# A change to a kernel

A Trainium2 kernel in Tile. Each change is traced through the code before it is run; then its result is given, and at the end why.

## The reference

~~~python
import math
import jax, jax.numpy as jnp
from jax import lax
import numpy as np
D_MODEL = 1024
BATCH = 1
SEQ = 2048
DEPTH = 1
MEM_LEN = 256
ATT_WIDTH = D_MODEL // 2
HEAD_DIM = 64
N_ATT_HEADS = ATT_WIDTH // HEAD_DIM
CONV_WIDTH = D_MODEL - ATT_WIDTH
CONV_K = 3
DILATED_PATTERNS = ((128, 1), (512, 4), (2048, 16))
N_MEM_HEADS = 4
MEM_HEAD_DIM = D_MODEL // N_MEM_HEADS
D_FF = 4 * D_MODEL
NORM_EPS = 1e-6
NEG_INF = -1e30
IN_COLS = 3 * ATT_WIDTH + 3 * CONV_WIDTH
kernel_name = "hybrid_dilated_attn_shortconv_block"
def rms_norm(x, g):
    xf = x.astype(jnp.float32)
    y = xf * lax.rsqrt(jnp.mean(xf * xf, axis=-1, keepdims=True) + NORM_EPS)
    return (y * g.astype(jnp.float32)).astype(x.dtype)
def dilated_window_attention(q, k, v, window, dilation):
    b, s, h, e = q.shape
    steps = window // dilation
    span = steps * dilation
    s_pad = -(-s // span) * span
    nb = s_pad // span
    pad = ((0, 0), (0, s_pad - s), (0, 0), (0, 0))
    def blocks(t):
        return jnp.pad(t, pad).reshape(b, nb, steps, dilation, h, e)
    def with_prev(t):
        prev = jnp.pad(t, ((0, 0), (1, 0), (0, 0), (0, 0), (0, 0), (0, 0)))[:, :-1]
        return jnp.concatenate([prev, t], axis=2)
    qb = blocks(q)
    kk = with_prev(blocks(k))
    vv = with_prev(blocks(v))
    scale = 1.0 / math.sqrt(e)
    scores = jnp.einsum('bnqrhe,bnkrhe->bnrhqk', qb, kk).astype(jnp.float32) * scale
    i = jnp.arange(steps)[:, None]
    j = jnp.arange(2 * steps)[None, :]
    band = (j >= i) & (j <= i + steps)
    has_prev = (jnp.arange(nb) > 0)[:, None, None]
    valid = band[None] & (has_prev | (j[None] >= steps))
    scores = jnp.where(valid[None, :, None, None], scores, NEG_INF)
    lse = jax.nn.logsumexp(scores, axis=-1)
    p = jnp.exp(scores - lse[..., None]).astype(v.dtype)
    o = jnp.einsum('bnrhqk,bnkrhe->bnqrhe', p, vv)
    o = o.reshape(b, s_pad, h, e)[:, :s]
    lse = jnp.transpose(lse, (0, 1, 4, 2, 3)).reshape(b, s_pad, h)[:, :s]
    return o, lse
def short_gated_conv(bg, cg, xc, conv_w):
    u = cg * xc
    up = jnp.pad(u, ((0, 0), (CONV_K - 1, 0), (0, 0)))
    s = u.shape[1]
    conv = sum(up[:, tap:tap + s] * conv_w[tap] for tap in range(CONV_K))
    return bg * conv
def hybrid_mixer(h, w_in, conv_w, g_attn_out, g_conv_out, w_out):
    b, s, _ = h.shape
    proj = h @ w_in
    q, k, v, bg, cg, xc = jnp.split(proj, 6, axis=-1)
    q = q.reshape(b, s, N_ATT_HEADS, HEAD_DIM)
    k = k.reshape(b, s, N_ATT_HEADS, HEAD_DIM)
    v = v.reshape(b, s, N_ATT_HEADS, HEAD_DIM)
    outs, lses = [], []
    for window, dilation in DILATED_PATTERNS:
        o, lse = dilated_window_attention(q, k, v, window, dilation)
        outs.append(o)
        lses.append(lse)
    mix_w = jax.nn.softmax(jnp.stack(lses, axis=0), axis=0)
    attn = jnp.einsum('pbsh,pbshe->bshe', mix_w, jnp.stack(outs, axis=0).astype(jnp.float32))
    attn = attn.astype(h.dtype).reshape(b, s, ATT_WIDTH)
    conv = short_gated_conv(bg, cg, xc, conv_w)
    merged = jnp.concatenate([rms_norm(attn, g_attn_out), rms_norm(conv, g_conv_out)], axis=-1)
    return merged @ w_out
def memory_cross_attention(h, mem_n, w_q_mem, w_kv_mem, w_o_mem):
    b, s, _ = h.shape
    q = (h @ w_q_mem).reshape(b, s, N_MEM_HEADS, MEM_HEAD_DIM)
    kv = mem_n @ w_kv_mem
    k, v = jnp.split(kv, 2, axis=-1)
    k = k.reshape(b, MEM_LEN, N_MEM_HEADS, MEM_HEAD_DIM)
    v = v.reshape(b, MEM_LEN, N_MEM_HEADS, MEM_HEAD_DIM)
    scores = jnp.einsum('bshe,bmhe->bhsm', q, k).astype(jnp.float32) / math.sqrt(MEM_HEAD_DIM)
    p = jax.nn.softmax(scores, axis=-1).astype(v.dtype)
    o = jnp.einsum('bhsm,bmhe->bshe', p, v).reshape(b, s, D_MODEL)
    return o @ w_o_mem
def squared_relu_mlp(h, w_up, w_down):
    a = jax.nn.relu(h @ w_up)
    return (a * a) @ w_down
def setup_inputs(seed: int = 0) -> dict:
    key = jax.random.key(seed)
    ks = jax.random.split(key, 17)
    f32 = jnp.float32
    def dense(k, fan_in, shape, gain=1.0):
        return jax.random.normal(k, shape, f32) * (gain * fan_in ** -0.5)
    def gain(k, n):
        return 1.0 + 0.02 * jax.random.normal(k, (n,), f32)
    return {
        "x": jax.random.normal(ks[0], (BATCH, SEQ, D_MODEL), f32),
        "mem": jax.random.normal(ks[1], (BATCH, MEM_LEN, D_MODEL), f32),
        "g_mix": gain(ks[2], D_MODEL),
        "w_in": dense(ks[3], D_MODEL, (D_MODEL, IN_COLS)),
        "conv_w": dense(ks[4], CONV_K, (CONV_K, CONV_WIDTH)),
        "g_attn_out": gain(ks[5], ATT_WIDTH),
        "g_conv_out": gain(ks[6], CONV_WIDTH),
        "w_out": dense(ks[7], D_MODEL, (D_MODEL, D_MODEL), 0.5),
        "g_xattn": gain(ks[8], D_MODEL),
        "g_mem": gain(ks[9], D_MODEL),
        "w_q_mem": dense(ks[10], D_MODEL, (D_MODEL, D_MODEL)),
        "w_kv_mem": dense(ks[11], D_MODEL, (D_MODEL, 2 * D_MODEL)),
        "w_o_mem": dense(ks[12], D_MODEL, (D_MODEL, D_MODEL), 0.5),
        "g_mlp": gain(ks[13], D_MODEL),
        "w_up": dense(ks[14], D_MODEL, (D_MODEL, D_FF)),
        "w_down": dense(ks[15], D_FF, (D_FF, D_MODEL), 0.5),
        "g_final": gain(ks[16], D_MODEL),
    }
def reference(x, mem, g_mix, w_in, conv_w, g_attn_out, g_conv_out, w_out,
              g_xattn, g_mem, w_q_mem, w_kv_mem, w_o_mem,
              g_mlp, w_up, w_down, g_final):
    for _ in range(DEPTH):
        x = x + hybrid_mixer(rms_norm(x, g_mix), w_in, conv_w, g_attn_out, g_conv_out, w_out)
        x = x + memory_cross_attention(rms_norm(x, g_xattn), rms_norm(mem, g_mem),
                                       w_q_mem, w_kv_mem, w_o_mem)
        x = x + squared_relu_mlp(rms_norm(x, g_mlp), w_up, w_down)
    return rms_norm(x, g_final)
_drawn_inputs = setup_inputs
def setup_inputs(seed=0):
    import zlib
    import numpy as np
    out = dict(_drawn_inputs(seed))
    spreads = {}
    factors = {'g_mix': 3.424,
     'g_attn_out': 8.0,
     'g_conv_out': 8.0,
     'g_xattn': 8.0,
     'g_mem': 8.0,
     'g_mlp': 4.941,
     'g_final': 2.866}
    for name, (base, spread) in spreads.items():
        noise = np.random.default_rng([zlib.crc32(name.encode()), seed]).standard_normal(out[name].shape)
        drawn = base * np.exp(spread * noise) if base else spread * noise
        out[name] = __import__('jax').numpy.asarray(drawn.astype(out[name].dtype))
    for name, factor in factors.items():
        out[name] = (out[name] * factor).astype(out[name].dtype)
    return out
~~~

## The kernel

This version passes the check below. Parts that the changes do not touch are left out, as marked.

~~~python
import concourse.bass as bass
from concourse import mybir
F32 = mybir.dt.float32
F32R = mybir.dt.float32r
AF = mybir.ActivationFunctionType
OP = mybir.AluOpType
AX = mybir.AxisListType
PSUM = bass.MemoryType.PSUM
T, D, FF, J = 2048, 1024, 4096, 256
KC = D // 128
NTB = T // 512
HT = 1024
EPS = 1e-6
NEG = -1e30
NPAGE, NW, NS = 20, 6, 10
def f(ap):
    return ap.bitcast(F32)
class Later:
    def __init__(self):
        self.t, self.n, self.todo = 0, 0, []
    def at(self, d, fn, *args):
        self.todo.append((self.t + d, self.n, fn, args))
        self.n += 1
    def tick(self):
        self.t += 1
        due = sorted(x for x in self.todo if x[0] <= self.t)
        self.todo = [x for x in self.todo if x[0] > self.t]
        for _, _, fn, args in due:
            fn(*args)
    def flush(self):
        while self.todo:
            self.tick()
def body(tc, a, out):
    with tc.manual_schedule():
        _body(tc, a, out)
def _body(tc, a, out):
    nc = tc.nc
    pe, dve, act, pool, sp = nc.tensor, nc.vector, nc.scalar, nc.gpsimd, nc.sync
    cp = tc.alloc_tile_pool(name="const", bufs=1)
    dp = tc.alloc_tile_pool(name="dram", bufs=1, space=bass.MemoryType.DRAM)
    mp = tc.alloc_tile_pool(name="main", bufs=1)
    pp = tc.alloc_tile_pool(name="psum", bufs=1, space=PSUM)
    lt = Later()
    later, tick = lt.at, lt.tick
    def page(shape, dt=F32):
        return mp.tile(shape, dt, name="pg", tag="pg", bufs=NPAGE)
    def w4(shape, dt=F32):
        return mp.tile(shape, dt, name="w4", tag="w4", bufs=NW)
    def s2(shape, dt=F32):
        return mp.tile(shape, dt, name="s2", tag="s2", bufs=NS)
    def bank(shape=(128, 512)):
        return pp.tile(list(shape), F32, name="ps", tag="ps", bufs=8)
    def const(name, shape):
        t = cp.tile(shape, F32, name=name)
        sp.dma_start(t, a[name])
        return t
    vd = dp.tile([3, T, 512], F32, name="vd")
    qkd = dp.tile([4, 4, 128, T], F32, name="qkd")
    bgd = dp.tile([NTB, 128, 4, 512], F32, name="bgd")
    ud = dp.tile([2, 128, 4, 512], F32, name="ud")
    cvd = dp.tile([4, 128, T], F32, name="cvd")
    atd = dp.tile([4, 128, T], F32, name="atd")
    x1d = dp.tile([KC, 128, T], F32, name="x1d")
    aqd = dp.tile([2, 2, 128, 4, 512], F32, name="aqd")
    wbd = dp.tile([2, 2, 128, 4, 512], F32, name="wbd")
    ptd = dp.tile([2, 2, 2, 128, 4, 512], F32, name="ptd")
    x2d = dp.tile([KC, 128, T], F32, name="x2d")
    memd = dp.tile([128, KC, J], F32, name="memd")
    mzd = dp.tile([4, 2, 3, 2, T], F32, name="mzd")
    btd = dp.tile([4, 3, 2, T], F32, name="btd")
    def split(hi, lo, src, eng=None):
        act.activation(hi, src, AF.Copy)
        (eng or dve).tensor_tensor(lo, src, f(hi), OP.subtract)
    def mm3(ps, items):
        n = len(items)
        for i, (wh, wl, xh, xl) in enumerate(items):
            pe.matmul(ps, wh, xh, start=i == 0, stop=False)
            pe.matmul(ps, wh, xl, start=False, stop=False)
            pe.matmul(ps, wl, xh, start=False, stop=i == n - 1)
    def rsqrt(dst, src, n, width):
        tmp = cp.tile([128, 32], F32, name="tmp", bufs=2)
        ms, s, r, t = (tmp[:, i * n:(i + 1) * n] for i in range(4))
        dve.tensor_scalar(ms, src, 1.0 / width, EPS, OP.mult, OP.add)
        act.activation(s, ms, AF.Sqrt)
        dve.reciprocal(r, s)
        dve.tensor_tensor(t, r, r, OP.mult)
        dve.tensor_tensor(t, t, ms, OP.mult)
        dve.tensor_scalar(t, t, -0.5, 1.5, OP.mult, OP.add)
        dve.tensor_tensor(dst, r, t, OP.mult)
    def rows(acc, to=None):
        n = acc.shape[1] // 128
        if to is None:
            to = cp.tile([128, 4], F32, name="rsum", bufs=3)[:, :n]
        tp = bank()[:, :n * 128]
        for j in range(n):
            pe.transpose(tp[:, j * 128:j * 128 + 128], acc[:, j * 128:j * 128 + 128], ident)
        dve.tensor_reduce(to, tp.rearrange("p (j c) -> p j c", c=128), op=OP.add, axis=AX.X)
        return to
    def rows_pe(acc):
        st = bank()
        n = acc.shape[1] // 128
        for j in range(n):
            pe.matmul(st[:, j:j + 1], acc[:, j * 128:j * 128 + 128], ones, start=True, stop=True)
        return st[:, :n]
    def bcast(r):
        rb = bank()
        n = r.shape[1]
        for j in range(n):
            pe.transpose(rb[:, j * 128:j * 128 + 128], r[:, j:j + 1].to_broadcast([128, 128]), ident)
        return rb[:, :n * 128]
    def rvec():
        return cp.tile([128, 8], F32, name="rvec", bufs=4)
    def addsq(acc, c, eng=None):
        if acc is None:
            acc = s2([128, c.shape[1]])
            act.activation(acc, c, AF.Square)
            return acc
        sq = s2([128, c.shape[1]])
        act.activation(sq, c, AF.Square)
        (eng or pool).tensor_tensor(acc, acc, sq, OP.add)
        return acc
    class Weights:
        def __init__(self, srcs, deep):
            self.srcs, self.deep, self.raw, self.hl = srcs, deep, {}, {}
        def load(self, i):
            if i >= len(self.srcs) or i in self.raw:
                return
            i -= i % 2
            t = page([128, 2, KC, 128])
            for j in range(2):
                self.raw[i + j] = t[:, j]
                sp.dma_start(t[:, j], self.srcs[i + j].rearrange("p (k c) -> p k c", k=KC))
        def split(self, i):
            if i < len(self.srcs) and i not in self.hl:
                self.load(i)
                self.hl[i] = w4([128, KC, 128], F32R), w4([128, KC, 128], F32R)
                for j, e in enumerate((dve if i else pool, pool)):
                    split(*(t_[:, 4 * j:4 * j + 4] for t_ in (*self.hl[i], self.raw[i])), e)
        def get(self, i):
            for d in range(2 + self.deep):
                self.split(i + d)
            for d in range(2, 7):
                self.load(i + d)
            return self.hl[i]
    order = (1, 2, 6, 7, 4, 5, 3)
    QUAD = [(0, 0), (0, 1), (1, 0), (1, 1)]
    DST = {1: (0, 0), 2: (0, 0), 6: (0, 1), 7: (1, 1), 4: (1, 0), 5: (1, 1), 3: (0, 1)}
    DONE = (2, 4, 5, 3)
    KIND = dict(enumerate(["vg", "ux", "qk"] * 2 + [None] * 2 + ["w", "w", "s", "s", "o", "o"] + ["up", "down"] * 8, -2))
    NS_ = len(KIND) - 2
    KEEP = {g: kd in ("ux", "qk", "up") or g == 1 for g, kd in KIND.items()}
    BQ = {g: {} for g in KIND}
    WQ, WP, OP_, S2_, TS, C = {}, {}, {}, {}, {}, {}
    LOOK = 4
    bk, pss, OUT = {}, {}, {}
    WSUM = ({3: (-2, -1, 4, 5), 2: (-2, -1, 4, 5), 1: (14, 15, 16, 17), 4: (18, 19, 20, 21)},
            {3: (-2, -1, 2, 4), 2: (-2, 0, 3, 5), 1: (10, 13, 14, 17), 4: (18, 19, 20, 21)})
    OSUM = ({3: (0, 1, 2, 3), 2: (0, 1, 2, 3), 4: (6, 7, 8, 9), 1: (10, 11, 12, 13)},
            {3: (7, 7, 8, 8), 4: (11, 11, 12, 12), 1: (15, 15, 16, 16)})
    def w_load(g, i, j):
        WQ[g, i, j] = t_ = page([128, 4, 512])
        kd = KIND[g]
        if kd == "s":
            for m in range(4):
                t0 = g % 2 * HT + i * 512 + m * 128
                sp.dma_start(t_[:, m].rearrange("p (k c) -> p k c", k=4),
                             x1d[4 * j:4 * j + 4, :, t0:t0 + 128].rearrange("k p c -> p k c"))
        elif kd == "o":
            sp.dma_start(t_, wbd[i, j])
        else:
            src, r = {"vg": ("w_in", 0), "ux": ("w_in", 8), "qk": ("w_in", 16), "w": ("w_out", 0)}.get(kd, ("w_" + kd, (g - 12) // 2 % 4 * 8))
            if kd == "w":
                j = 1 - j
            sp.dma_start(t_, a[src][r + 4 * i:r + 4 * i + 4, :, j * 512:j * 512 + 512].rearrange("m p c -> p m c"))
    def w_hi(n):
        g, r = divmod(n, 28)
        p, m = order[r // 4], r % 4
        src = S2_[m] if p in (6, 3) else WQ[g, *{1: (0, 0), 2: (0, 1), 7: (0, 0), 4: (1, 1), 5: (1, 0)}[p]][:, m]
        if KIND[g] == "vg" and m > 1:
            WP[n] = t_ = page([128, 2, 4, 256], F32R) if m == 2 else WP[n - 1]
            hi, lo = (t_[:, l, :, m % 2 * 128:m % 2 * 128 + 128] for l in range(2))
            src = src.rearrange("p (k c) -> p k c", k=4)
        else:
            WP[n] = t_ = w4([128, 2, 4, 128], F32R)
            hi, lo = (t_[:, l].rearrange("p k c -> p (k c)") for l in range(2))
        act.activation(hi, src, AF.Copy)
        WP["lo", n] = lo, src, hi
    def w_lo(n, eng):
        lo, src, hi = WP.pop(("lo", n))
        eng.tensor_tensor(lo, src, f(hi), OP.subtract)
    def w_sum(g, i, m):
        a11, a12, a21, a22 = (WQ[g, i_, j][:, m] for i_, j in QUAD)
        eng = pool if g == 6 and m > 1 else dve
        if i == 3:
            eng.tensor_tensor(a11, a11, a21, OP.subtract)
        if i == 2:
            S2_[m] = s2([128, 512])
            eng.tensor_tensor(S2_[m], a22, a11, OP.subtract)
        if i == 1:
            dve.tensor_tensor(a21, a21, a22, OP.add)
        if i == 4:
            dve.tensor_tensor(S2_[m], a12, S2_[m], OP.subtract)
    def o_sum(g, i, k):
        b11, b12, b21, b22 = (BQ[g][q][:, k] for q in QUAD)
        if g == -2:
            x, kx, y, op, to = {3: (b22, 4, b12, OP.subtract, b12), 2: (b11, 0, b12, OP.add, b11),
                                4: (b21, 4, b11, OP.subtract, b21), 1: (b22, 4, b11, OP.subtract, b11)}[i]
            dve.scalar_tensor_tensor(to, x, g_mix[:, kx + k:kx + k + 1], y, op0=OP.mult, op1=op)
            return
        if KEEP[g]:
            x, y, op = {3: (b12, b11, OP.subtract), 4: (b21, b12, OP.subtract), 1: (b22, b12, OP.subtract)}[i]
            to = TS[g, i, k] = s2([128, 512])
        else:
            x, y, op, to = {3: (b22, b12, OP.subtract, b12), 2: (b11, b12, OP.add, b11),
                            4: (b21, b11, OP.subtract, b21), 1: (b22, b11, OP.subtract, b11)}[i]
        dve.tensor_tensor(to, x, y, op)
    def o_hi(o, k):
        g, r = divmod(o, 7)
        p = order[r]
        if k == 0:
            OP_[o] = [page([128, 4, 512], F32R) for l in range(2)]
        if KEEP[g] and p in (7, 4, 5):
            src = TS[g, {7: 3, 4: 4, 5: 1}[p], k]
        else:
            q = ({1: (0, 0), 2: (1, 0), 6: (0, 1), 3: (1, 1)} if KEEP[g] else
                 {1: (0, 0), 2: (1, 0), 6: (0, 0), 7: (0, 1), 4: (1, 0), 5: (0, 0), 3: (1, 1)})[p]
            src = BQ[g][q][:, k]
        hi, lo = (OP_[o][l][:, k] for l in range(2))
        gk = {1: k, 2: 4 + k, 3: 4 + k}.get(p) if g == -2 else None
        if gk is None:
            act.activation(hi, src, AF.Copy)
        else:
            act.activation(hi, src, AF.Copy, scale=g_mix[:, gk:gk + 1])
        OP_["lo", o, k] = lo, src, hi, gk
    def o_lo(o, k, eng):
        lo, src, hi, gk = OP_.pop(("lo", o, k))
        if gk is None:
            eng.tensor_tensor(lo, src, f(hi), OP.subtract)
        else:
            eng.scalar_tensor_tensor(lo, src, g_mix[:, gk:gk + 1], f(hi), op0=OP.mult, op1=OP.subtract)
    plan, post = {}, {}
    def put(n, *job):
        plan.setdefault(n, []).append(job)
    def after(n, *job):
        post.setdefault(n, []).append(job)
    def w_eng(n):
        g = n // 28
        if g == -2:
            return dve if n in (V0 + 13, V0 + 15, V0 + 17) else pool
        return dve if n % 4 == 1 and (KIND[g] in ("ux", "up", "down") and g != 19 or g == 10) else pool
    steps = [n for n in range(-56, NS_ * 28) if KIND[n // 28]]
    W0, V0 = 6 * 28, -56
    def w_at(n):
        if W0 <= n < W0 + 4:
            return W0 + (-2, -1, 0, 0)[n - W0], W0 + (-1, 0, 0, 1)[n - W0]
        if V0 + 8 <= n < V0 + 12:
            return (V0 + 7 + (n - V0 - 8) // 2,) * 2
        return n - LOOK, n - LOOK + 1
    def o_at(n, k):
        if n == V0:
            return n - 4, n - 4
        if n == V0 + 8:
            return (V0 + 6 + k // 2,) * 2
        return n - 4 + k // 2, n - 3 + k // 2
    for n in steps:
        put(w_at(n)[0], w_hi, n)
        if n % 4 == 0:
            for k in range(4):
                put(o_at(n, k)[0], o_hi, n // 4, k)
    put(V0 + 4, lambda: x_half())
    for n in steps:
        put(w_at(n)[1], w_lo, n, w_eng(n))
        if n % 4 == 0:
            for k in range(4):
                put(o_at(n, k)[1], o_lo, n // 4, k, dve)
    for g in KIND:
        if KIND[g]:
            for fn, tab in ((w_sum, WSUM[KEEP[g]]), (o_sum, OSUM[KEEP[g]])):
                for i, ds in tab.items():
                    for m, d in enumerate(ds):
                        if g == 6 and i in (2, 3):
                            d = (1, 2, 4, 5)[m] if fn is w_sum else (3, 3, 4, 4)[m]
                        if g == -2 and i in (2, 3):
                            d = (6 if fn is w_sum else 5) + m // 2
                        if g == -2 and fn is o_sum and i == 4:
                            d = 8 + m
                        put(28 * g + d, fn, g, i, m)
        if KIND[g] and g + 1 < NS_ and KIND[g + 1]:
            for d, q in ((13, (0, 0)), (19, (1, 1)), (21, (1, 0)), (22, (0, 1))):
                after(28 * g + d, w_load, g + 1, *q)
    def ahead(n):
        for fn, *args in plan.pop(n, ()):
            fn(*args)
    def behind(n):
        for fn, *args in post.pop(n, ()):
            fn(*args)
    def done(n):
        g, r = divmod(n, 28)
        OUT[KIND[g]](g, order[r // 4], r % 4, pss.pop(n))
    def step(n, prev=True):
        if prev:
            done(n - 1)
        ahead(n)
        pss[n] = mlp_mm(n)
        behind(n)
        tick()
    def mlp_mm(n, cols=slice(0, 512), mid=None):
        r = n % 28
        p, m = order[r // 4], r % 4
        if cols.start == 0:
            if p in (1, 2, 5):
                bk[p, m] = bank()
        ps = bk[{6: 1, 7: 1, 4: 1, 3: 5}.get(p, p), m][:, cols]
        wt, o = WP[n], OP_[n // 4]
        if KIND[n // 28] == "vg" and m > 1:
            for t in range(2):
                ts = slice((2 * m - 4 + t) * 128, (2 * m - 3 + t) * 128)
                for k in range(4):
                    for j, (l, x) in enumerate(((0, 0), (0, 1), (1, 0))):
                        pe.matmul(ps[:, t * 256:t * 256 + 256], o[x][:, k, ts], wt[:, l, k],
                                  start=t == k == j == 0 and p in (1, 2, 5), stop=k == 3 and j == 2, skip_group_check=True)
            return ps
        for k in range(4):
            for j, (l, x) in enumerate(((0, 0), (0, 1), (1, 0))):
                pe.matmul(ps, wt[:, l, k], o[x][:, k, cols], start=k == 0 and j == 0 and p in (1, 2, 5),
                          stop=k == 3 and j == 2, skip_group_check=True)
            if mid and k == 1:
                mid()
        return ps
    def half(hf, j):
        return slice(hf * HT + j * 512, hf * HT + j * 512 + 512)
    acc_ = {}
    def square(key, y, eng):
        sq = s2([128, 512])
        act.activation(sq, y, AF.Square)
        if key not in acc_:
            acc_[key] = sq
        else:
            later(1, eng.tensor_tensor, acc_[key], acc_[key], sq, OP.add)
    def dma(dst, src):
        sp.dma_start(dst, src)
    XH = [{}, {}]
    BQ.update({-1: XH[0], 0: XH[0], 1: XH[1], 2: XH[1], 3: XH[1]})
    XR, rx, rbx = BQ[-2], {}, {}
    def h_load(to, hf, i, j):
        to[i, j] = page([128, 4, 512])
        sp.dma_start(to[i, j], a["xT"][:, 4 * i:4 * i + 4, half(hf, j)])
    WQ[-2, 0, 0] = page([128, 4, 512])
    XR[0, 0] = page([128, 4, 512])
    g_mix = cp.tile([128, KC], F32, name="g_mix")
    sp.dma_start(WQ[-2, 0, 0][:, 0], a["w_in"][0, :, :512])
    for k in range(4):
        sp.dma_start(XR[0, 0][:, k], a["xT"][:, k, :512])
        if k == 0:
            sp.dma_start(g_mix, a["g_mix"])
    for m in range(1, 4):
        sp.dma_start(WQ[-2, 0, 0][:, m], a["w_in"][m, :, :512])
    ones = cp.tile([128, 1], F32, name="ones")
    dve.memset(ones, 1.0)
    dummy = cp.tile([128, 1], F32, name="dummy")
    act.activation(dummy, ones, AF.Sqrt)
    WQ[-2, 0, 1] = page([128, 4, 512])
    sp.dma_start(WQ[-2, 0, 1][:, 0], a["w_in"][0, :, 512:])
    h_load(XR, 0, 1, 0)
    for m in range(1, 4):
        sp.dma_start(WQ[-2, 0, 1][:, m], a["w_in"][m, :, 512:])
    h_load(XR, 0, 0, 1)
    h_load(XR, 0, 1, 1)
    w_load(-2, 1, 0)
    WQ[-2, 1, 1] = page([128, 4, 512])
    for m in range(4):
        sp.dma_start(WQ[-2, 1, 1][:, m], a["w_in"][4 + m, :, 512:])
    ident = const("ident", [128, 128])
    g_ac = const("g_ac", [128, KC])
    g_x = const("g_xattn", [128, KC])
    g_mem = const("g_mem", [128, KC])
    g_mlp = const("g_mlp", [128, KC])
    g_fin = const("g_final", [128, KC])
    cw = const("conv_w", [128, 4, 3])
    r1 = cp.tile([128, 16], F32, name="r1")
    r1s = cp.tile([128, 16], F32, name="r1s")
    ss2 = cp.tile([128, 16], F32, name="ss2")
    rc = cp.tile([128, 16], F32, name="rc")
    X01 = XR[0, 1]
    def x_half():
        XR[0, 1] = page([128, 4, 512])
        for k in range(4):
            act.activation(XR[0, 1][:, k], X01[:, k], AF.Copy, scale=g_mix[:, k:k + 1])
    def h_sq(hf, i, j, k):
        x = XH[1][i, j] if hf else X01 if (i, j) == (0, 1) else XR[i, j]
        square(("x", hf, j), x[:, k], pool)
    def h_rows(hf, j):
        st = rows(acc_["x", hf, j])
        rx[hf, j] = rvec()
        rsqrt(rx[hf, j][:, :4], st, 4, D)
    def h_rb(hf, j):
        rbx[hf, j] = s2([128, 512])
        act.activation(rbx[hf, j], bcast(rx[hf, j][:, :4]), AF.Copy)
    def h_scale(hf, i, j, k):
        x = XH[hf][i, j][:, k]
        dve.scalar_tensor_tensor(x, x, g_mix[:, 4 * i + k:4 * i + k + 1], rbx[hf, j], op0=OP.mult, op1=OP.mult)
    def h_sum(hf, k):
        b11, b12, b21, b22 = (XH[hf][q][:, k] for q in QUAD)
        dve.tensor_tensor(b12, b22, b12, OP.subtract)
        dve.tensor_tensor(b12, b11, b12, OP.add)
    def store_v(b, i, vs):
        a_, rr = divmod(b, 4)
        cs = slice(i * 256, i * 256 + 256)
        sp.dma_start(vd[2, b * 128:b * 128 + 128, cs], vs)
        sp.dma_start(vd[1].rearrange("(n rr a u) c -> rr a n u c", n=4, rr=4, a=4)[rr, a_][:, :, cs], vs)
        sp.dma_start(vd[0].rearrange("(n r u) c -> r n u c", n=16, r=16)[b][:, :, cs], vs)
    def vg_out(g, p, m, ps):
        i, j = DST[p]
        if (g, i, j) not in C:
            C[g, i, j] = page([128, 4, 512])
        c = C[g, i, j][:, m]
        if p in (1, 6, 7, 4):
            act.activation(c, ps, AF.Copy)
        else:
            dve.tensor_tensor(c, ps, c, OP.add)
        if p in DONE:
            later(9 if g < 0 and p == 2 else 1, vg_done, g, i, j, m)
# ... lines 423 to 456 left out
    U, BG, CY = {}, {}, {}
# ... lines 458 to 477 left out
    def qk_split(g, i, j, m, src):
        if m % 2 == 0:
            bk["k"] = page([128, 2, 2, 512], F32R)
        t_ = bk["k"][:, m % 2]
        act.activation(t_[:, 0], src, AF.Copy)
        later(1, dve.tensor_tensor, t_[:, 1], src, f(t_[:, 0]), OP.subtract)
        for l in range(2):
            later(1 + l, dma, qkd[m, 2 * i + l, :, half(g // 3, j)], f(t_[:, l]))
    def qk_out(g, p, m, ps):
# ... lines 487 to 495 left out
        else:
            dve.tensor_tensor(c, ps, c, OP.add)
            qk_split(g, i, j, m, c)
    OUT.update(vg=vg_out, ux=ux_out, qk=qk_out)
    def u_load(j):
        U[0, j] = page([128, 4, 512])
        sp.dma_start(U[0, j], ud[j])
    def bg_load(hf, j):
        BG[hf, j] = page([128, 4, 512])
        sp.dma_start(BG[hf, j], bgd[2 * hf + j])
    def u_edge():
        U["e"] = [None] * 4
        for c in range(4):
            if c % 2 == 0:
                t_ = s2([128, 2, 2, 128])
                dve.memset(t_[:, :, :, 0:1], 0.0)
            dve.tensor_copy(t_[:, c % 2, :, 1:128], U[1, 1][:, c].rearrange("p (r u) -> p r u", u=128)[:, 2:4, 0:127])
            U["e"][c] = t_[:, c % 2].rearrange("p r u -> p (r u)")
# ... lines 514 to 518 left out
        before = U[(tb - 1) // 2, (tb - 1) % 2][:, c] if tb else U["e"][c]
# ... lines 520 to 527 left out
    def conv_tap(y, u, before, w):
        n = before.shape[1]
        dve.scalar_tensor_tensor(y[:, n:], u[:, :512 - n], w, y[:, n:], op0=OP.mult, op1=OP.add)
        dve.scalar_tensor_tensor(y[:, :n], before, w, y[:, :n], op0=OP.mult, op1=OP.add)
    def conv_rows(tb):
        rsqrt(rc[:, tb * 4:tb * 4 + 4], rows(acc_["c", tb]), 4, 512)
# ... lines 534 to 541 left out
    def mem_load(src):
        mem["x"] = page([128, KC, J])
        sp.dma_start(mem["x"], src)
    def mk(k):
        return mem["x"][:, k]
    def mem_sum(k):
        mem["acc"] = addsq(mem.get("acc"), mk(k), dve)
    def mem_rows():
        st = rows(mem["acc"])
        mem["r"] = rvec()
        rsqrt(mem["r"][:, :2], st, 2, D)
    def mem_scale(k):
        if k == 0:
            mem["rb"] = bcast(mem["r"][:, :2])
        dve.scalar_tensor_tensor(mk(k), mk(k), g_mem[:, k:k + 1], mem["rb"], op0=OP.mult, op1=OP.mult)
        if k == 7:
            later(2, dma, memd, mem["x"])
    def mem_pages():
        mem["hl"] = [page([128, KC, J], F32R) for l in range(2)]
    def mem_split(k):
        split(mem["hl"][0][:, k], mem["hl"][1][:, k], mk(k), pool)
    WS2 = Weights([a["w_kv"][i] for i in range(8)] + [a["w_qT"][i] for i in range(8)], True)
    for n, fn, *args in ((32, mem_load, a["memT"]), (40, mem_rows), (94, mem_load, memd), (98, mem_pages),
                         (98, WS2.load, 0), (106, WS2.load, 2), (109, WS2.load, 4), (108, WS2.split, 0), (109, WS2.split, 1)):
# ... lines 566 to 575 left out
    K, QT, VT = {}, {}, {}
    def load_q(pr):
        for h in range(2):
            QT[pr, 2, h] = t_ = page([128, T], F32R)
            for l in range(2):
                sp.dma_start(f(t_[l * 64:l * 64 + 64]), qkd[pr, l, h * 64:h * 64 + 64])
    def order_q(pr, pat, b):
        h, b = divmod(b, 4)
        if b == 0:
            QT[pr, pat, h] = page([128, T], F32R)
        src, to = f(QT[pr, 2, h])[:, b * 512:b * 512 + 512], QT[pr, pat, h]
        if pat:
            to = to.rearrange("p (n rr a u) -> p a rr n u", n=4, rr=4, a=4)[:, b]
            pool.tensor_copy(to, src.rearrange("p (rr n u) -> p rr n u", rr=4, n=4))
        else:
            to = to.rearrange("p (n b r u) -> p b r n u", n=16, b=4, r=4)[:, b]
            src = src.rearrange("p (r n u) -> p r n u", r=4, n=16)
            if b % 2:
                act.activation(to, src, AF.Copy)
            else:
                dve.tensor_copy(to, src)
    def load_k(pr, h, i):
        K[pr, h, i] = t_ = page([128, T], F32R)
        src = qkd[pr, 2 + i, h * 64:h * 64 + 64]
        sp.dma_start(f(t_[0:64]), src)
        if pr:
            sp.dma_start(f(t_[64:128]), src)
    def dup_k(h, i):
        dve.tensor_copy(K[0, h, i][64:128], f(K[0, h, i][0:64]))
    def load_v(pr, pat):
        VT[pr, pat] = t_ = page([128, 16, 128])
        sp.dma_start(t_, vd[pat].rearrange("(b q) c -> q b c", q=128)[:, :, pr * 128:pr * 128 + 128])
# ... lines 608 to 612 left out
    QO = (0, 2, 4, 6, 8, 9, 11, 13)
    def halves(t_, pat):
        if pat == 1:
            return t_.rearrange("p (a h u) -> p h a u", a=4, h=2)
        return t_.rearrange("p (r h u) -> p h r u", r=16, h=2)
    def first(pat, b):
        return pat == 2 or (pat == 1 and b < 4) or (pat == 0 and b == 0)
    def qk(i):
        pr, pat, b = units[i]
        if pat == 2 and b == 0:
            stat[pr] = cp.tile([128, 2, 96], F32, name="stat", bufs=2)
# ... lines 624 to 634 left out
        S = bank()
        Sm = s2([128, 512])
        P = s2([128, 512])
# ... lines 638 to 640 left out
        for h in range(2):
# ... lines 642 to 650 left out
            else:
                n0 = max(b - 1, 0) * 8
                kv = [t_.rearrange("p (r u) -> p r u", r=16)[:, :, n0:n0 + 16] for t_ in kt]
            pe.matmul(Sh, qv, kv[0], start=True, stop=False)
            pe.matmul(Sh, qv, kv[1], start=False, stop=True)
        for h in range(2):
            Sh = S[:, h * 256:h * 256 + 256]
# ... lines 658 to 678 left out
    def kblocks(i):
        pr, pat, b = units[i]
        if first(pat, b):
            return [(0, b)]
        return [(0, b - 4 if pat == 1 else b - 1), (1, b)]
    def tr(i):
        kbs = kblocks(i)
        pt = bank()
        t_ = s2([128, 2, 2, 128])
        for j, (half, _) in enumerate(kbs):
            for h in range(2):
                pe.transpose(pt[:, j * 256 + h * 128:j * 256 + h * 128 + 128],
                             PR[i][:, h * 256 + half * 128:h * 256 + half * 128 + 128], ident)
        w = 256 * len(kbs)
        dve.tensor_copy(t_.rearrange("p i h q -> p (i h q)")[:, :w], pt[:, :w])
        PTT[i] = t_
    def pv(i):
# ... lines 696 to 702 left out
        V = VT[pr, pat]
        for j, (_, kb) in enumerate(kbs):
            for h in range(2):
                pe.matmul(nps[h * 64:h * 64 + 64, b % 4], V[:, kb, h * 64:h * 64 + 64], PTT[i][:, j, h],
                          start=j == 0, stop=j == len(kbs) - 1, skip_group_check=True)
        if b % 4 == 3:
            g = b // 4
# ... lines 710 to 719 left out
    def comb_t(pr):
        cb["s"] = ts_ = w4([128, 2, 128])
        for i in range(2):
            tp = bank()[:96, :128]
            pe.transpose(tp, stat[pr][:, i], ident)
            dve.tensor_copy(ts_[:96, i], tp)
    def comb_st(pr):
        ts_ = cb["s"]
        for i in range(2):
            d = mzd[pr, i]
            for h in range(2):
                sp.dma_start(d[0, h].rearrange("(r b u) -> b r u", r=16, b=16), ts_[h * 16:h * 16 + 16, i])
                sp.dma_start(d[1, h].rearrange("(a b u) -> b a u", a=4, b=16), ts_[32 + h * 16:48 + h * 16, i])
            sp.dma_start(d[2].rearrange("h (b q) -> (h b) q", b=16), ts_[64:96, i])
    def comb_ld(pr):
        cb["w"] = w4([128, 14, 32])
        for i in range(2):
            sp.dma_start(cb["w"][:, i * 3:i * 3 + 3],
                         mzd[pr, i].rearrange("p h t -> p (h t)").rearrange("p (g c) -> g p c", c=32))
# ... lines 739 to 755 left out
    def comb_bt(pr):
        sp.dma_start(btd[pr].rearrange("p h t -> p (h t)").rearrange("p (g c) -> g p c", c=32), cb["w"][:, 6:9])
    def comb_tb(pr, tb, eng, bts):
        ts = slice(tb * 512, tb * 512 + 512)
        N = [NT[pr, i] for i in range(3)]
        n = 0
        for i in range(3):
            for x, y, op in ((N[i], bts[i], OP.mult), (N[0], N[i][:, ts], OP.add))[:2 if i else 1]:
                x = x[:, ts]
                if pr == 3:
                    later(n if tb else n // 2, eng.tensor_tensor, x, x, y, op)
                else:
                    eng.tensor_tensor(x, x, y, op)
                n += 1
    def comb_ldb(pr, tb, eng, d1, d2):
        ts = slice(tb * 512, tb * 512 + 512)
        b01 = w4([128, 2, 512])
        b2 = (s2 if pr == 3 else w4)([128, 512])
        bts = [b01[:, 0], b01[:, 1], b2]
        for h in range(2):
            hs = slice(h * 64, h * 64 + 64)
            sp.dma_start(b01[hs], btd[pr, 0:2, h, ts].unsqueeze(0).to_broadcast([64, 2, 512]))
            sp.dma_start(b2[hs], btd[pr, 2, h:h + 1, ts].to_broadcast([64, 512]))
        later(d1, comb_tb, pr, tb, eng, bts)
        if pr < 3 or tb > 1:
            later(d2, dma, atd[pr, :, ts], NT[pr, 0][:, ts])
# ... lines 782 to 795 left out
    def y_load(i, tb):
        yb[i, tb] = d = {"y": page([128, 4, 512])}
        n = 4 if i or tb > 1 else 3
        ts = slice(tb * 512, tb * 512 + 512)
        sp.dma_start(d["y"][:, :n], (atd, cvd)[i][:n, :, ts].rearrange("k p t -> p k t"))
        d["k"] = [d["y"][:, k] for k in range(n)]
        if n == 3:
            d["k"].append(NT[3, 0][:, ts])
        if i:
            d["r"] = rc[:, tb * 4:tb * 4 + 4]
    def y_sum(i, tb):
        d = yb[i, tb]
        acc = None
        for k in range(4):
            acc = addsq(acc, d["k"][k], dve)
        d["acc"] = acc
    def y_rows(i, tb):
        d = yb[i, tb]
        st = rows_pe(d["acc"])
        d["r"] = rvec()[:, :4]
        rsqrt(d["r"], st, 4, 512)
    def y_rb(i, tb):
        d = yb[i, tb]
        d["rb"] = bcast(d["r"])
    def y_k(i, tb, k):
        d = yb[i, tb]
        dve.scalar_tensor_tensor(d["y"][:, k], d["k"][k], g_ac[:, 4 * i + k:4 * i + k + 1], d["rb"],
                                 op0=OP.mult, op1=OP.mult)
    def y_scale(i, tb, t0, step=0):
        later(t0, y_rb, i, tb)
        for k in range(4):
            later(t0 + step * k, y_k, i, tb, k)
    A = {}
    K5 = [page([128, KC, J], F32R) for l in range(2)]
    def fold_q(t):
# ... lines 831 to 838 left out
        for fc in range(KC):
            ps = bk["f"][fc // 2][:, fc % 2 * J:fc % 2 * J + J]
            for j, (st_, mv) in enumerate(((wh, kh), (wh, kl), (wl, kh))):
                pe.matmul(ps, st_[:, fc], mv, start=e == 0 and j == 0 and fc % 2 == 0, stop=e == 1 and j == 2,
                          skip_group_check=True)
            if e and fc % 2:
                for i in range(2):
                    fk = fc - 1 + i
                    to = A[fk // 4, h // 2][:, fk % 4, h % 2 * J:h % 2 * J + J]
                    src, g = bk["f"][fc // 2][:, i * J:i * J + J], g_x[:, fk:fk + 1]
                    if fc % 4 == 1:
                        act.activation(to, src, AF.Copy, scale=g)
                    else:
                        dve.tensor_scalar(to, src, g, None, OP.mult)
        if e and h % 2:
            for i in range(2):
                later(1 if h == 1 else 14 + 4 * i, dma, aqd[i, h // 2], A[i, h // 2])
    def mem_proj(t, w, KV, eng):
        ps = bank()[:, :J]
        mm3(ps, [(w[0][:, k], w[1][:, k], mem["hl"][0][:, k], mem["hl"][1][:, k]) for k in range(KC)])
        split(KV[0][:, t], KV[1][:, t], ps, eng)
# ... lines 860 to 878 left out
    WS = Weights([a["w_kv"][i] for i in range(8, 16)] + [a["w_o"][i] for i in range(8)], True)
# ... lines 880 to 902 left out
    R = {}
    def r_load(g, i, j):
        R[g, i, j] = page([128, 4, 512])
        ts = half(g % 2, j)
        sp.dma_start(R[g, i, j], a["xT"][:, 4 * i:4 * i + 4, ts] if g < 8 else
                     x1d[4 * i:4 * i + 4, :, ts].rearrange("k p t -> p k t"))
    def x1_rows(tb, acc):
        st = rows_pe(acc)
        rsqrt(r1[:, tb * 4:tb * 4 + 4], st, 4, D)
        dve.tensor_scalar(r1s[:, tb * 4:tb * 4 + 4], r1[:, tb * 4:tb * 4 + 4], -1.0 / 16, None, OP.mult)
        dve.tensor_scalar(r1[:, tb * 4:tb * 4 + 4], r1[:, tb * 4:tb * 4 + 4], 1.0 / 16, None, OP.mult)
    def x2_rows(tb, acc):
        rows(acc, ss2[:, tb * 4:tb * 4 + 4])
    def res_out(g, p, m, ps):
        t = g % 2
        i, j = DST[p]
        y = R[g, i, j][:, m]
        dve.tensor_tensor(y, ps, y, OP.add)
        if p in DONE:
            square((g, j), y, pool)
            if m == 3:
                later(1, dma, (x1d if g < 8 else x2d)[4 * i:4 * i + 4, :, half(t, j)].rearrange("k p t -> p k t"), R[g, i, j])
            if (p, m) in ((4, 3), (3, 3)):
                later(3, x1_rows if g < 8 else x2_rows, 2 * t + j, acc_[g, j])
    PT = {}
    def b_load(g, i, j):
        BQ[g][i, j] = page([128, 4, 512])
        sp.dma_start(BQ[g][i, j], aqd[i, j] if g < 10 else ptd[g - 10, i, j])
    def soft_out(g, p, m, ps):
        i, j = DST[p]
        if (g, i, j) not in C:
            C[g, i, j] = page([128, 4, 512])
        P = C[g, i, j][:, m]
# ... lines 936 to 939 left out
        sm = cp.tile([128, 8], F32, name="small", bufs=6)
# ... lines 941 to 952 left out
    def soft_norm(P2, sm):
        dve.reciprocal(sm[:, 6:8], sm[:, 4:6])
        for h in range(2):
            dve.tensor_scalar(P2[:, h], P2[:, h], sm[:, 6 + h:7 + h], None, OP.mult)
    def soft_t(g, i, j, m, P):
        pt = bank((128, 4, 128))
        for k in range(4):
            pe.transpose(pt[:, k], P[:, k * 128:k * 128 + 128], ident)
        if m == 0:
            PT[g, j, i] = page([128, 4, 512])
        act.activation(PT[g, j, i][:, :, m * 128:m * 128 + 128], pt, AF.Copy)
        if m == 3:
            later(1, dma, ptd[g - 8, j, i], PT[g, j, i])
    X, Y = [{}, {}], {}
    ssr = {}
    FIN = 14
    def x_load(hf, i, j):
        X[hf][i, j] = page([128, 4, 512])
        sp.dma_start(X[hf][i, j], x2d[4 * i:4 * i + 4, :, half(hf, j)].rearrange("k p t -> p k t"))
    def x_rs(hf):
        ssr[hf] = rvec()
        rsqrt(ssr[hf], ss2[:, hf * 8:hf * 8 + 8], 8, D)
    def x_rb(hf, j):
        ssr["rb", hf, j] = bcast(ssr[hf][:, j * 4:j * 4 + 4])
    def x_scale(hf, j, k):
        x = X[hf][k // 4, j][:, k % 4]
        dve.scalar_tensor_tensor(x, x, g_mlp[:, k:k + 1], ssr["rb", hf, j], op0=OP.mult, op1=OP.mult)
    def x_sum(hf, k):
        b11, b12, b21, b22 = (X[hf][i, j][:, k] for i, j in QUAD)
        dve.tensor_tensor(b12, b22, b12, OP.subtract)
        dve.tensor_tensor(b12, b11, b12, OP.add)
    def y_in(hf, i, j):
        Y[hf, i, j] = page([128, 4, 512])
        sp.dma_start(Y[hf, i, j], x2d[4 * i:4 * i + 4, :, half(hf, j)].rearrange("k p t -> p k t"))
    def up_out(g, p, m, ps):
        i, j = DST[p]
        if (g, i, j) not in C:
            BQ[g + 1][i, j] = C[g, i, j] = page([128, 4, 512])
        c = C[g, i, j][:, m]
        if p in (1, 6, 7):
# ... lines 993 to 1000 left out
    def fin_rows(hf, j):
        st = rows(acc_["y", hf, j])
        ssr["f", hf, j] = rvec()
        rsqrt(ssr["f", hf, j][:, :4], st, 4, D)
    def fin_rb(hf, j):
        ssr["fb", hf, j] = bcast(ssr["f", hf, j][:, :4])
    def fin_m(hf, j, k):
        y = Y[hf, k // 4, j][:, k % 4]
        dve.scalar_tensor_tensor(y, y, g_fin[:, k:k + 1], ssr["fb", hf, j], op0=OP.mult, op1=OP.mult)
        if k % 4 == 3:
            sp.dma_start(out[k - 3:k + 1, :, half(hf, j)].rearrange("k p t -> p k t"), Y[hf, k // 4, j])
    def final(hf, j):
        later(1, fin_rows, hf, j)
        d = 2 if hf else FIN
        later(d, fin_rb, hf, j)
        for k in range(KC):
            later(d + 1 + (k // 2 if hf else k), fin_m, hf, j, k)
    def down_out(g, p, m, ps):
        q, hf = (g - 12) // 2 % 4, (g - 12) // 8
        i, j = DST[p]
        y = Y[hf, i, j][:, m]
        dve.tensor_tensor(y, ps, y, OP.add)
        if q == 3 and p in DONE:
            square(("y", hf, j), y, dve if hf and j and p == 3 else pool)
            if (p, m) in ((4, 3), (3, 3)):
                later(1, final, hf, j)
            if hf == 1 and j == 1:
                act.activation(y, y, AF.Copy, scale=g_fin[:, 4 * i + m:4 * i + m + 1])
# ... lines 1029 to 1032 left out
    def y_put(i, tb):
        BQ[6 + tb // 2][1 - i, tb % 2] = yb[i, tb]["y"]
    for i, tb, d in ((1, 2, 8), (1, 3, 10), (0, 2, 12), (0, 3, 13)):
        after(W0 + d, y_load, i, tb)
# ... lines 1037 to 1047 left out
    XLD = {(0, 0): 4, (1, 0): 6, (1, 1): 12, (0, 1): 13}
    XSC = {(0, 0): (9, 11, 13, 15), (1, 0): (20, 21, 22, 23), (1, 1): (21, 22, 23, 24), (0, 1): (27, 28, 29, 30)}
    for hf in range(2):
# ... lines 1051 to 1063 left out
        for q in range(4):
            BQ[12 + 8 * hf + 2 * q] = X[hf]
    OUT.update(w=res_out, s=soft_out, o=res_out, up=up_out, down=down_out)
    B = {}
    V5 = [page([128, KC, J], F32R) for l in range(2)]
    def fold_o(t):
# ... lines 1070 to 1077 left out
        for jb in range(2):
            jl = slice(jb * 128, jb * 128 + 128)
            for nh in range(2):
                ns = slice(nh * 4, nh * 4 + 4)
                ps = bk["f"][jb][nh]
                for j, (st_, mv) in enumerate(((vh, wh), (vh, wl), (vl, wh))):
                    pe.matmul(ps, st_[:, jl], mv[:, ns], start=e == 0 and j == 0, stop=e == 1 and j == 2)
                if e:
                    k = h % 2 * 2 + jb
                    to = B[nh, h // 2].rearrange("p m (k c) -> p m k c", k=4)[:, :, k]
                    src = ps.rearrange("p (m c) -> p m c", m=4)
                    if nh:
                        dve.tensor_copy(to, src)
                    else:
                        act.activation(to, src, AF.Copy)
        if e and h % 2:
            for i in range(2):
# ... lines 1095 to 1126 left out
    def last_mm(h, mid=None):
        cs = slice(h * 256, h * 256 + 256)
        y = Y[1, 0, 1][:, 3, cs]
        dve.tensor_tensor(y, mlp_mm(n, cs, mid), y, OP.add)
        act.activation(sq[h], y, AF.Square)
    def last_rows(h):
        st = bk["st"]
        for j in range(2):
            c = 2 * h + j
            pe.matmul(st[:, c:c + 1], acc_["y", 1, 1][:, c * 128:c * 128 + 128], ones, start=True, stop=False)
            pe.matmul(st[:, c:c + 1], sq[h][:, j * 128:j * 128 + 128], ones, start=False, stop=True)
        rsqrt(rv[h][:, :2], st[:, 2 * h:2 * h + 2], 2, D)
    def last_rb(h):
        rbp[h] = bcast(rv[h][:, :2])
        act.activation(rbs[h], rbp[h], AF.Copy)
    def last_out(h, *work):
        cs = slice(h * 256, h * 256 + 256)
        hs = slice(HT + 512 + h * 256, HT + 768 + h * 256)
        for (i, j), eng in work:
            for m in (2 * j, 2 * j + 1):
                y = Y[1, i, 1][:, m, cs]
                if (i, m) == (0, 3):
                    dve.scalar_tensor_tensor(y, y, g_fin[:, 3:4], rbp[h], op0=OP.mult, op1=OP.mult)
                else:
                    eng.tensor_tensor(y, y, rbs[h] if eng is pool else rbp[h], OP.mult)
            k = 4 * i + 2 * j
            sp.dma_start(out[k:k + 2, :, hs].rearrange("k p t -> p k t"), Y[1, i, 1][:, 2 * j:2 * j + 2, cs])
# ... lines 1154 to 1166 left out
def _layouts(inp):
# ... lines 1168 to 1172 left out
    def feat(m):
        return np.ascontiguousarray(m.reshape(-1, 128, m.shape[1]).transpose(1, 0, 2))
    def mtiles(w):
        k, m = w.shape
        return np.ascontiguousarray(w.reshape(k // 128, 128, m // 128, 128).transpose(2, 1, 0, 3)
                                    .reshape(m // 128, 128, k))
    def col(g):
        return np.ascontiguousarray(g.reshape(-1, 128).T)
# ... lines 1181 to 1195 left out
    o["ident"] = np.eye(128, dtype=np.float32)
    def mask(qi, ki, kb, cur):
        ok = ((kb == cur - 1) & (ki >= qi)) | ((kb == cur) & (ki <= qi))
        return np.where(ok, np.float32(0), np.float32(NEG)).astype(np.float32)
    ms = []
# ... lines 1201 to 1212 left out
def kernel(**inputs):
# ... lines 1214 to 1219 left out
    aps = {n: nc.dram_tensor(n, v.shape, mybir.dt.from_np(v.dtype), kind="ExternalInput").ap()
           for n, v in arrays.items()}
    out = nc.dram_tensor("out_0_dram", (KC, 128, T), F32, kind="ExternalOutput").ap()
# ... lines 1223 to 1230 left out
~~~

## The check

Each version is built for the chip and then run in the instruction-level simulator with its race detector on. The run must end, and the outputs must be finite and agree with the reference within bounds. A version can fail by a data race, a semaphore race, a deadlock, NaN or inf, wrong values, a read of memory that it has not written, or a refusal by the build. The simulator fills memory that was never written with NaN and refuses most reads of bytes that still belong to an earlier tile. Tile gives a tile its slot at its first write; tiles of one tag take their slots in the order in which the code first writes them, while other ready work may be reordered; a deadlock over slots is found when the kernel is built.

## Change 1, to the kernel above

~~~diff
--- before.py
+++ after.py
@@ -152,6 +152,7 @@
     BQ = {g: {} for g in KIND}
     WQ, WP, OP_, S2_, TS, C = {}, {}, {}, {}, {}, {}
     LOOK = 4
+    WHOLE = {(g, p) for g in range(-2, 12) if KIND[g] and (g == -2) for p in ((4, 5) if g == -2 else (2, 4))}
     bk, pss, OUT = {}, {}, {}
     WSUM = ({3: (-2, -1, 4, 5), 2: (-2, -1, 4, 5), 1: (14, 15, 16, 17), 4: (18, 19, 20, 21)},
             {3: (-2, -1, 2, 4), 2: (-2, 0, 3, 5), 1: (10, 13, 14, 17), 4: (18, 19, 20, 21)})
@@ -172,10 +173,14 @@
             if kd == "w":
                 j = 1 - j
             sp.dma_start(t_, a[src][r + 4 * i:r + 4 * i + 4, :, j * 512:j * 512 + 512].rearrange("m p c -> p m c"))
+    def w_src(g, p, m):
+        return S2_[m] if p in (6, 3) else WQ[g, *{1: (0, 0), 2: (0, 1), 7: (0, 0), 4: (1, 1), 5: (1, 0)}[p]][:, m]
     def w_hi(n):
         g, r = divmod(n, 28)
         p, m = order[r // 4], r % 4
-        src = S2_[m] if p in (6, 3) else WQ[g, *{1: (0, 0), 2: (0, 1), 7: (0, 0), 4: (1, 1), 5: (1, 0)}[p]][:, m]
+        if (g, p) in WHOLE:
+            return
+        src = w_src(g, p, m)
         if KIND[g] == "vg" and m > 1:
             WP[n] = t_ = page([128, 2, 4, 256], F32R) if m == 2 else WP[n - 1]
             hi, lo = (t_[:, l, :, m % 2 * 128:m % 2 * 128 + 128] for l in range(2))
@@ -186,6 +191,8 @@
         act.activation(hi, src, AF.Copy)
         WP["lo", n] = lo, src, hi
     def w_lo(n, eng):
+        if (n // 28, order[n % 28 // 4]) in WHOLE:
+            return
         lo, src, hi = WP.pop(("lo", n))
         eng.tensor_tensor(lo, src, f(hi), OP.subtract)
     def w_sum(g, i, m):
@@ -214,17 +221,20 @@
             x, y, op, to = {3: (b22, b12, OP.subtract, b12), 2: (b11, b12, OP.add, b11),
                             4: (b21, b11, OP.subtract, b21), 1: (b22, b11, OP.subtract, b11)}[i]
         dve.tensor_tensor(to, x, y, op)
+    def o_src(g, p, k):
+        if KEEP[g] and p in (7, 4, 5):
+            return TS[g, {7: 3, 4: 4, 5: 1}[p], k]
+        q = ({1: (0, 0), 2: (1, 0), 6: (0, 1), 3: (1, 1)} if KEEP[g] else
+             {1: (0, 0), 2: (1, 0), 6: (0, 0), 7: (0, 1), 4: (1, 0), 5: (0, 0), 3: (1, 1)})[p]
+        return BQ[g][q][:, k]
     def o_hi(o, k):
         g, r = divmod(o, 7)
         p = order[r]
+        if (g, p) in WHOLE:
+            return
         if k == 0:
             OP_[o] = [page([128, 4, 512], F32R) for l in range(2)]
-        if KEEP[g] and p in (7, 4, 5):
-            src = TS[g, {7: 3, 4: 4, 5: 1}[p], k]
-        else:
-            q = ({1: (0, 0), 2: (1, 0), 6: (0, 1), 3: (1, 1)} if KEEP[g] else
-                 {1: (0, 0), 2: (1, 0), 6: (0, 0), 7: (0, 1), 4: (1, 0), 5: (0, 0), 3: (1, 1)})[p]
-            src = BQ[g][q][:, k]
+        src = o_src(g, p, k)
         hi, lo = (OP_[o][l][:, k] for l in range(2))
         gk = {1: k, 2: 4 + k, 3: 4 + k}.get(p) if g == -2 else None
         if gk is None:
@@ -233,6 +243,8 @@
             act.activation(hi, src, AF.Copy, scale=g_mix[:, gk:gk + 1])
         OP_["lo", o, k] = lo, src, hi, gk
     def o_lo(o, k, eng):
+        if (o // 7, order[o % 7]) in WHOLE:
+            return
         lo, src, hi, gk = OP_.pop(("lo", o, k))
         if gk is None:
             eng.tensor_tensor(lo, src, f(hi), OP.subtract)
@@ -311,6 +323,8 @@
             if p in (1, 2, 5):
                 bk[p, m] = bank()
         ps = bk[{6: 1, 7: 1, 4: 1, 3: 5}.get(p, p), m][:, cols]
+        if (n // 28, p) in WHOLE:
+            return whole_mm(n, p, m, ps)
         wt, o = WP[n], OP_[n // 4]
         if KIND[n // 28] == "vg" and m > 1:
             for t in range(2):
@@ -326,6 +340,19 @@
                           stop=k == 3 and j == 2, skip_group_check=True)
             if mid and k == 1:
                 mid()
+        return ps
+    def whole_mm(n, p, m, ps):
+        g = n // 28
+        for t in range(2 if KIND[g] == "vg" and m > 1 else 1):
+            for k in range(4):
+                x, to = o_src(g, p, k), ps
+                w = w_src(g, p, m)[:, k * 128:k * 128 + 128]
+                if KIND[g] == "vg" and m > 1:
+                    b = 2 * m - 4 + t
+                    qi = {2: (0, 1), 4: (1, 1), 5: (1, 0)}[p]
+                    w, x = x[:, b * 128:b * 128 + 128], WQ[g, *qi][:, 2:4, k * 128:k * 128 + 128]
+                    to = ps[:, t * 256:t * 256 + 256].rearrange("p (j c) -> p j c", j=2)
+                pe.matmul(to, w, x, start=t == k == 0 and p in (1, 2, 5), stop=k == 3, skip_group_check=True)
         return ps
     def half(hf, j):
         return slice(hf * HT + j * 512, hf * HT + j * 512 + 512)
~~~

### Trace

1. The diff, hunk by hunk.
 - `WHOLE` is a new set. `range(-2, 12)` filtered by `g == -2` with `(4, 5)` gives {(-2, 4), (-2, 5)}.
 - `w_src` is factored out of `w_hi`. `w_hi` and `w_lo` return early for WHOLE, so no `w4` tile, no `pg` tile for m = 2, and no `WP` key.
 - `o_src` is factored out of `o_hi`. `o_hi` and `o_lo` return early, so two `pg` pages fewer per product.
 - `mlp_mm` branches to `whole_mm` after the bank choice. The added `return ps` ends `mlp_mm`.
 - `whole_mm` issues F32 matmuls straight from the `WQ` and `XR` pages into banks `bk[1, m]` or `bk[5, m]`.

2. Which steps change? V0 = -56 and `order = (1, 2, 6, 7, 4, 5, 3)`, so p = 4 is n = V0+16..V0+19 and p = 5 is V0+20..V0+23. `KIND[-2]` is "vg" and `KEEP[-2]` is False, because "vg" is not in the list and g is not 1. Thus `o_src` takes the second table: p = 4 reads `BQ[-2][1, 0]`, p = 5 reads `BQ[-2][0, 0]`. This is the tile the removed code chose. The names `KIND` and `KEEP` are read after their definitions. Closed.

3. Was a gain lost with `o_hi`? The removed path scaled by g_mix only where `gk = {1: k, 2: 4 + k, 3: 4 + k}.get(p)` is not None. For p = 4 and p = 5 it is None, and the hi copy plus `lo = src - hi` stood for the plain source. For these two, the gain is already inside the sums: `4: (b21, 4, b11, OP.subtract, b21)` and `1: (b22, 4, b11, OP.subtract, b11)`. Reading the tile raw is the same operand. Closed.

4. Are the activation sums complete and still intact at the later read? Sum 4 is put at `d = 8 + m`, V0+8..V0+11, and sum 1 from OSUM at V0+10..V0+13. Chunk 0: b21 is written at V0+8 reading b11; b11 is rewritten at V0+10. Chunk 3: V0+11 and V0+13. The p = 6 read of the earlier b11 is at `V0 + 6 + k // 2`, so V0+6 and V0+7, ahead of V0+10.
 The new reads are b21 at V0+16..V0+19 and b11 at V0+20..V0+23, against V0+12..V0+14 and V0+16..V0+18 before. Does a printed line write these tiles in between? `x_half` replaces only `XR[0, 1]`; `h_scale` and `h_sum` write `XH`, not `XR`. `h_sq` only reads. The body of `vg_done` is left out, so its lines are not judged. No printed writer falls in the gap.

5. The weight side. p = 4 reads `WQ[-2, 1, 1]`; `w_sum` reads a22 for i = 2 and i = 1 and never writes it. p = 5 reads `WQ[-2, 1, 0]`, written by i = 1, `a21 = a21 + a22`, at V0+14..V0+17 for m = 0..3. The first p = 5 matmul is V0+20. For m = 2 at V0+22 the slice `[:, 2:4]` also needs m = 3, written at V0+17. After V0+17 the i = 4 jobs write `S2_` only. `ahead(n)` precedes `mlp_mm(n)`, and Tile adds the DVE to PE wait since it tracks the access to the page. Closed.

6. Shapes for m < 2. `w_src(g, p, m)` is [128, 512]; with k = 3 the slice is columns 384..511, matching the old `rearrange("p k c -> p (k c)")`. `w` is [128, 128] stationary, x is [128, 512] moving, and `ps` is [128, 512], 2 KiB: one bank. The Trainium skill's TensorE page gives a moving maximum of 128×512 for every dtype. Legal.

7. Shapes for m = 2, 3. The old token slice was `(2 * m - 4 + t) * 128`; the new `b` is the same: m = 2 gives 0, 1 and m = 3 gives 2, 3. The roles swap as before: x is stationary [128, 128], and weights move. The old wide tile held m = 2 in columns 0..127 and m = 3 in 128..255 per k. The new moving operand `[:, 2:4, k * 128:...]` is [128, 2, 128], with j = 0 being m = 2, and the output is viewed as `p (j c) -> p j c`, j = 2, so c = 128. Column order agrees. `qi` gives (1, 1) for 4 and (1, 0) for 5, as `w_src`. The partition dimension is dim 0 on each operand. Closed.

8. Start bits. p = 4 uses `{..., 4: 1}`, bank `bk[1, m]`, opened by p = 1; its start is False on all matmuls, so it adds. p = 5 opens `bk[5, m]` with start only at `t == k == 0`. For m = 2, t = 1 lands on columns 256..511 with start False: the PSUM page says the first start clears bits over the whole 2 KiB bank, so the first such matmul overwrites and k = 1..3 add. A second start at t = 1 would be harmful to an unfinished group, but none is issued. p = 3 then adds onto bank 5 with its own F32R operands. Closed.

9. Is F32 legal and accurate enough? `rows_pe` and `pv` already feed F32 tiles to `pe.matmul` for both operands, so the build takes the dtype; accumulation is fp32 in PSUM whichever operand dtype is used. One full product replaces hi·hi + hi·lo + lo·hi, so accuracy should not drop. The group mixes F32R products (p = 1, 6, 7) with F32 ones, but only fp32 sums meet in the bank.

10. Missing keys. `mlp_mm` returns before `wt, o = WP[n], OP_[n // 4]`. `w_lo` and `o_lo` return before `pop`. The `m == 2 else WP[n - 1]` chain runs inside one product, so p = 3 does not look at p = 5. `done` pops `pss[n]`, and `whole_mm` returns `ps`. Closed.

11. Do longer page lifetimes make a slot deadlock? Formerly b21 was last read about V0+14, b11 about V0+18, a22 at V0+17, a21 at V0+20. Now they end at V0+19, V0+23, V0+19 and V0+23. In exchange, the two `OP_` pages of p = 4 (V0+12..V0+19) and of p = 5 (V0+16..V0+23) vanish, as do the `WP` pages (about V0+14..V0+19 and V0+18..V0+23). In each interval at least as many pages leave as stay longer, and the removed ones were released by the same PE steps. Demand on the 20 slots falls; `w4` demand falls too.

12. Removed ACT, DVE and Pool work: no semaphore is written by hand, and the readers of those tiles were the matmuls that are gone. Neighbours on PE are the steps before and after, in program order.

13. Weighing: the riskiest new access is the p = 5 read of b11 and a21, tiles rewritten in place. OSUM entry 1 ending at V0+13 and WSUM entry 1 ending at V0+17 close it, both before V0+20. The remaining doubt is the left-out `vg_done` and slot behaviour. The forecast is a pass.

Verdict before the run: it passes the check (chance of passing: 88 in 100).

### Result

The version passed the check.

## Why change 1 passed

A near version gave wrong values:

~~~text
output 0 (1, 2048, 1024): relative error 5.772e-01 (under 2e-2 is asked for); farthest at (0, 1082, 347): -5.423460006713867 for 8.560237884521484
~~~

From that version to this one:

~~~diff
--- before.py
+++ after.py
@@ -153,5 +153,5 @@
     WQ, WP, OP_, S2_, TS, C = {}, {}, {}, {}, {}, {}
     LOOK = 4
-    WHOLE = {(g, p) for g in range(-2, 12) if KIND[g] for p in ((4, 5) if g == -2 else (2, 4))}
+    WHOLE = {(g, p) for g in range(-2, 12) if KIND[g] and (g == -2) for p in ((4, 5) if g == -2 else (2, 4))}
     bk, pss, OUT = {}, {}, {}
     WSUM = ({3: (-2, -1, 4, 5), 2: (-2, -1, 4, 5), 1: (14, 15, 16, 17), 4: (18, 19, 20, 21)},
~~~

`whole_mm` reads `o_src(g, p, k)` at the matmul, where the removed code read it two to four steps before the product's first matmul through `o_hi` and `o_lo`. Where `KEEP` is False the Winograd-style sums in `o_sum` rewrite those tiles in place, so each sum must come wholly before or wholly after the new reads. Code order decides this.

For g = -2, the sum into b21 runs at V0+8 to V0+11 and the last sum into b11 at V0+10 to V0+13. Products 4 and 5 read them at V0+16 to V0+19 and V0+20 to V0+23. The weight sum into a21 ends at V0+17. Every read therefore finds the finished sum.

The near version also admitted p = 2 and p = 4 for every other listed group. For groups 6 to 11, `KEEP` is False and product 2 wants the original b21. `OSUM` entry `4: (6, 7, 8, 9)` starts rewriting it at step 6, and `step` calls `ahead(n)` before `mlp_mm(n)`. At step 6 (m = 2) chunk 0 is already b21 - b11, and at step 7 chunks 0 and 1 are. Tile orders these accesses, so the result is finite and wrong. The farthest element, token 1082 and feature 347, lies in the second half's block (0, 0), m = 2, which product 2 at step 6 feeds; this likely ties the message to it. The filter `(g == -2)` removes those products.

The trace in hindsight. The forecast was right. Step 4 decided it, by setting the sums' last steps, V0+11 and V0+13, against the first reads at V0+16 and V0+20; step 5 did the same for a21, V0+17 against V0+20. Step 4 left the body of `vg_done` unjudged, and step 11 counted pages without a full slot map; the pass settles both for the build and the simulator. It also settles the F32 operands of step 9 for the check. Running these operands on a chip is not run.

To carry over. When a matmul reads a source directly instead of a copy made earlier, compare its new read step with every in-place rewrite of that source, including rewrites issued just ahead of the same step's matmul.
